# A change to a kernel

A Trainium2 kernel in raw Bass. Each change is traced through the code before it is run; then its result is given, and at the end why.

## The inputs

From the reference program:

~~~python
D_MODEL = 2048
BATCH = 1
SEQ = 256
DEPTH = 2
N_HEADS = 32
HEAD_DIM = 64
SWA_KV_HEADS = 4
SWA_WINDOW = 128
Q_BLOCK = 128
NSA_KV_HEADS = 4
CMP_LEN = 32
CMP_STRIDE = 16
CMP_HIDDEN = 512
SEL_LEN = 64
SEL_TOPK = 16
NSA_WINDOW = 512
D_FF = 5632
CONV_WIDTH = 3
RMS_EPS = 1e-6
MASK_VALUE = -1e30
FORCE_VALUE = 1e30
N_MIXERS = 2
N_SWA_LAYERS = (DEPTH + 1) // 2
N_NSA_LAYERS = DEPTH // 2
SWA_IN = N_HEADS * HEAD_DIM + 2 * SWA_KV_HEADS * HEAD_DIM
NSA_IN = N_HEADS * HEAD_DIM + 6 * NSA_KV_HEADS * HEAD_DIM + 3 * N_HEADS
F32 = jnp.float32
kernel_name = 'hybrid_swa_sink_nsa_convffn'
_drawn_inputs = setup_inputs
def setup_inputs(seed: int = 0) -> dict:
    key = jax.random.key(seed)
    ks = iter(jax.random.split(key, 32))
    def rnd(shape, scale):
        return jax.random.normal(next(ks), shape, jnp.float32) * scale
    HD = N_HEADS * HEAD_DIM
    return {
        'x': rnd((BATCH, SEQ, D_MODEL), 1.0),
        'norm_g': 1.0 + rnd((DEPTH, 4, D_MODEL), 0.02),
        'swa_w_in': rnd((N_SWA_LAYERS, D_MODEL, SWA_IN), D_MODEL ** -0.5),
        'swa_b_in': rnd((N_SWA_LAYERS, SWA_IN), 0.02),
        'swa_sinks': rnd((N_SWA_LAYERS, N_HEADS), 0.5),
        'swa_w_o': rnd((N_SWA_LAYERS, HD, D_MODEL), HD ** -0.5),
        'swa_b_o': rnd((N_SWA_LAYERS, D_MODEL), 0.02),
        'nsa_w_in': rnd((N_NSA_LAYERS, D_MODEL, NSA_IN), D_MODEL ** -0.5),
        'nsa_cmp_pe': rnd((N_NSA_LAYERS, 2, CMP_LEN, HEAD_DIM), 0.1),
        'nsa_cmp_w1': rnd((N_NSA_LAYERS, 2, CMP_LEN * HEAD_DIM, CMP_HIDDEN), (CMP_LEN * HEAD_DIM) ** -0.5),
        'nsa_cmp_b1': rnd((N_NSA_LAYERS, 2, CMP_HIDDEN), 0.02),
        'nsa_cmp_w2': rnd((N_NSA_LAYERS, 2, CMP_HIDDEN, HEAD_DIM), CMP_HIDDEN ** -0.5),
        'nsa_cmp_b2': rnd((N_NSA_LAYERS, 2, HEAD_DIM), 0.02),
        'nsa_w_o': rnd((N_NSA_LAYERS, HD, D_MODEL), HD ** -0.5),
        'ffn_w_gate': rnd((DEPTH, D_MODEL, D_FF), D_MODEL ** -0.5),
        'ffn_w_up': rnd((DEPTH, D_MODEL, D_FF), D_MODEL ** -0.5),
        'ffn_conv_w': rnd((DEPTH, CONV_WIDTH, D_FF), CONV_WIDTH ** -0.5),
        'ffn_conv_b': rnd((DEPTH, D_FF), 0.02),
        'ffn_w_down': rnd((DEPTH, D_FF, D_MODEL), D_FF ** -0.5),
    }
def setup_inputs(seed=0):
    import zlib
    import numpy as np
    out = dict(_drawn_inputs(seed))
    spreads = {}
    factors = {'nsa_cmp_b1': 6.862, 'nsa_cmp_b2': 4.131, 'ffn_conv_b': 3.557}
    for name, (base, spread) in spreads.items():
        noise = np.random.default_rng([zlib.crc32(name.encode()), seed]).standard_normal(out[name].shape)
        drawn = base * np.exp(spread * noise) if base else spread * noise
        out[name] = jnp.asarray(drawn.astype(out[name].dtype))
    for name, factor in factors.items():
        out[name] = (out[name] * factor).astype(out[name].dtype)
    return out
~~~

## The kernel

This version passes the check below. Parts that the changes do not touch are left out, as marked.

~~~python
from contextlib import ExitStack
import numpy as np
import concourse.bass as bass
from concourse import mybir
F32 = mybir.dt.float32
F32R = mybir.dt.float32r
ALU = mybir.AluOpType
ACT = mybir.ActivationFunctionType
P = 128
S = 256
D = 2048
F = 5632
# ... lines 13 to 15 left out
HPG = NH // GROUPS
KT = D // P
FT = F // P
UNIT = 512
UT = UNIT // P
NF = F // UNIT
CK = 2
CW = CK * UNIT
RING = 4
CH = KT // CK
CHF = FT // CK
FC = CK * P
# ... lines 28 to 34 left out
TT = S // P
NP = 16
KV0, Q0, O0, FF0, DN0 = 0, 1, 5, 9, 31
KC1, KS1, KW1, WK1, WV1, Q1, O1, FF1, DN1 = 35, 36, 37, 38, 39, 40, 44, 48, 70
# ... lines 39 to 46 left out
LAG = 2
# ... lines 48 to 53 left out
PAIR_ROWS = 2 * NP
STACK_ROWS = 3 * PAIR_ROWS
STACK_AFTER = {3: (0,), 5: (1,), 7: (2, 3)}
LAST_STACK_BEFORE = {3: (0,), 5: (1,), 7: (2,)}
# ... lines 58 to 74 stand in the diff
    return CH * u + (CHF - CH) * longer
CHUNKS = first_chunk(UNITS)
MIXED_AT = first_chunk(KS1)
def used_up(u, c=CH - 1):
# ... lines 79 to 81 left out
def end_of(u):
    if u in (O0, O1):
        return first_chunk(u) + 14
    if u in (DN0, DN0 + 2, DN1, DN1 + 2):
        return first_chunk(u) + first_done(u)
    return first_chunk(u + 1)
def is_down(u):
    return DN0 <= u < DN0 + 4 or u >= DN1
def down_chunks(u):
    return DOWN_ORDERS[u in (DN0 + 2, DN1 + 2)]
def first_done(u):
    return max(i for i, (k, c) in enumerate(down_chunks(u)) if k == 0) + 1
def fold_at(u, n):
    return down_chunks(u).index((0, FOLDED[n]))
def fold_of(u, i):
    for n in range(FOLDS):
# ... lines 98 to 117 left out
def pair_steps():
    per, slots = len(attention_pairs(0)), CH * UT
    last = (GROUPS - 1) * per
    final = 2 * (per + LAG + 1) - 1
# ... lines 122 to 131 left out
def block_steps():
    unit = CH * UT
# ... lines 134 to 155 left out
def block_pairs(b):
    first = (2 * HPG // 2 + 1) * (b // 4) + 1 + 2 * (b % 4)
# ... lines 158 to 165 left out
def build_program(nc, x, gains, stream, b_in, b_o, sinks, conv, pe, b1, w2, b2k, b2v, w_gates, out):
    with ExitStack() as ctx:
        def sb(name, shape, dt=F32, c=ctx):
            return c.enter_context(nc.sbuf_tensor(name, [P] + shape if isinstance(shape, list) else shape, dt))
        def sem(name):
            return ctx.enter_context(nc.semaphore(name))
        sets = [ctx.enter_context(nc.psum_tensor(f"set{i}", [P, UT, 512], F32)) for i in range(2)]
# ... lines 173 to 177 left out
        whi = sb("whi", [RING, CW], F32R)
        wlo = sb("wlo", [RING, CW], F32R)
# ... lines 180 to 182 left out
        with ExitStack() as c:
            fold_w = sb("fold_w", [4, UNIT], F32, c)
        with ExitStack() as c:
            fold_w_lo = sb("fold_w_lo", [4, UNIT], F32R, c)
# ... lines 187 to 201 left out
        conv_sb = sb("conv_sb", [2, NF, 4 * UT])
# ... lines 203 to 218 left out
        with ExitStack() as c:
            hs = sb("hs", [KT, 2 * S], F32R, c)
        with ExitStack() as c:
            with ExitStack() as c2:
                bo_rows = sb("bo_rows", [D], F32, c2)
            with ExitStack() as c2:
                fold_w_hi = sb("fold_w_hi", [4, UNIT], F32R, c2)
            sb("hold_bo", [D], F32, c)
            gain_rows = sb("gain_rows", [D], F32, c)
# ... lines 228 to 235 stand in the diff
            gate_in = sb("gate_in", [UT, S + 2], F32, c)
            gate = sb("gate", [UT, S], F32, c)
            cw = sb("cw", [UT, 4], F32, c)
# ... lines 239 to 249 stand in the diff
            with ExitStack() as c2:
                xT = sb("xT", [KT, S], F32, c2)
            with ExitStack() as c2:
                os_ = sb("os", [KT, 2 * S], F32R, c2)
            with ExitStack() as c2:
# ... lines 255 to 258 left out
            with ExitStack() as c2:
                qg = sb("qg", [UT, S], F32, c2)
            with ExitStack() as c2:
                block_f = sb("block_f", [KT, GROUPS * NC], F32, c2)
            with ExitStack() as c2:
                z_sb = sb("z_sb", [UNIT], F32, c2)
            sb("hold_q", [UT * S], F32, c)
            with ExitStack() as c2:
                k_raw = sb("k_raw", [2, 2, S], F32, c2)
                v_raw = sb("v_raw", [2, 2, S], F32, c2)
            with ExitStack() as c2:
# ... lines 270 to 275 left out
            with ExitStack() as c2:
# ... lines 277 to 286 left out
            with ExitStack() as c2:
                probs = sb("probs", [2, 2, 2, CAUSAL], F32, c2)
            with ExitStack() as c2:
# ... lines 290 to 299 left out
            with ExitStack() as c2:
                cmp_h = sb("cmp_h", [2, UT, GROUPS * NC], F32, c2)
                w2k_sb = sb("w2k_sb", [UT, P], F32, c2)
                w2v_sb = sb("w2v_sb", [UT, HD], F32, c2)
            with ExitStack() as c2:
                stack_c = sb("stack_c", [UT, S], F32R, c2)
                probs_c = sb("probs_c", [TT, HPG, NP], F32, c2)
# ... lines 307 to 312 stand in the diff
        h_hi_first, h_first = sem("h_hi_first"), sem("h_first")
        half_ready, evacuated = sem("half_ready"), sem("evacuated")
        const_in, late_in, filled = sem("const_in"), sem("late_in"), sem("filled")
        gains_in, rows_in, bo_in = sem("gains_in"), sem("rows_in"), sem("bo_in")
# ... lines 317 to 347 left out
        vc_rep_hi, turned_low = sem("vc_rep_hi"), sem("turned_low")
        v_parted, rows_merged, turned_masked = sem("v_parted"), sem("rows_merged"), sem("turned_masked")
        cmp_made, vc_rep_ready, v_staged, cmp_step = sem("cmp_made"), sem("vc_rep_ready"), sem("v_staged"), sem("cmp_step")
# ... lines 351 to 356 stand in the diff
        passed_dve, passed_pool = sem("passed_dve"), sem("passed_pool")
        out_ready, out_done = sem("out_ready"), sem("out_done")
        diag_part, last_x, out_turned, last_copied = sem("diag_part"), sem("last_x"), sem("out_turned"), sem("last_copied")
# ... lines 360 to 362 left out
        def items_before(layer, g=0):
# ... lines 364 to 417 left out
        def _(sp):
# ... lines 419 to 453 left out
            def fetch_down(u):
                for i, (k, c) in enumerate(down_chunks(u)):
# ... lines 456 to 459 left out
                    else:
                        sp.wait_ge(fold_w_made, 3 * (folds_before(u) + before + 1))
# ... lines 462 to 487 left out
        def _(pool):
# ... lines 489 to 495 left out
            nc.gpsimd.tensor_tensor(fold[:], ident[:, 0:HD], ident[:, HD:P], ALU.add).then_inc(filled, 1)
# ... lines 497 to 499 left out
            def step(ins):
                pool_sem[0] += 1
                ins.then_inc(made, 1)
                pool.wait_ge(made, pool_sem[0])
# ... lines 504 to 513 left out
            def bias_tables(layer):
# ... lines 515 to 522 left out
                if layer == 1:
# ... lines 524 to 545 left out
                    nc.gpsimd.tensor_tensor(own_pair[:], own_pair[:], own_head[:, 4:6], ALU.add).then_inc(cmp_made, 1)
# ... lines 547 to 566 left out
            for layer in range(2):
                if layer == 1:
                    pool.wait_ge(chunk_used, first_chunk(KC1))
                    nc.gpsimd.memset(blocks[0][:, :, :, GROUPS * NC:HD].bitcast(F32), 0.0).then_inc(pads_ready, 1)
                    nc.gpsimd.memset(blocks[1][:, :, :, GROUPS * NC:HD].bitcast(F32), 0.0).then_inc(pads_ready, 1)
                else:
                    pool.wait_ge(chunk_used, 2)
                if layer == 1:
                    pool.wait_ge(chunk_used, MIXED_AT + BLOCK_SPLITS[-1] + 1)
# ... lines 576 to 580 left out
                def normalize(m):
                    i, kind = pair_item(layer, m)
# ... lines 583 to 589 left out
                    for h, s in enumerate(pair_heads(layer, m)):
                        i, kind = attention_items(layer)[s]
                        if kind == "swa":
                            e = probs[:, b % 2, n, h, :]
                            nc.gpsimd.tensor_tensor(e[:, P:S], e[:, P:S], e[:, S:CAUSAL], ALU.add).then_inc(rows_merged, 1)
# ... lines 595 to 611 left out
                def next_bias(m):
# ... lines 613 to 615 left out
                    for h, s in enumerate(pair_heads(layer, m)):
                        i, kind = attention_items(layer)[s]
# ... lines 618 to 621 left out
                        t = bias_c[:].rearrange("p a b n -> p (a b n)") if kind == "cmp" else bias[:, i, :]
# ... lines 623 to 642 left out
                ff = FF0 if layer == 0 else FF1
                pool.wait_ge(chunk_used, first_chunk(ff))
                nc.gpsimd.tensor_copy(cw[:].rearrange("p a b -> p (a b)"), conv_sb[:, layer, 0, :]).then_inc(cw_ready, 1)
                with pool.Fori(1, NF) as f:
# ... lines 647 to 652 stand in the diff
            def chunk(c, last_c, g, slot, u, rhs, width, kt0, at, tile_before=None, spread=0):
                w = width
                for j in range(CK):
                    first, final = c == 0 and j == 0, c == last_c and j == CK - 1
                    r = rhs(kt0 + j)
                    def high(t):
                        cols = slice(j * UNIT + t * P, j * UNIT + (t + 1) * P)
                        return mm(sets[set_of(u)][:, t, 0:2 * w], whi[:, slot, cols], r, start=first, stop=final)
                    def low(t):
                        cols = slice(j * UNIT + t * P, j * UNIT + (t + 1) * P)
                        return mm(sets[set_of(u)][:, t, w:2 * w], wlo[:, slot, cols], r[:, 0:w], start=False, stop=False)
# ... lines 664 to 696 left out
                last.then_inc(chunk_used, 1)
            def unit(u, source, lp=None, width=S, waits=None, tile_before=None, after_chunk=None, spread=0, done=0):
                n = CH
                v = before_in_set(u)
                more_g, more_e = (lp[0] * lp[1], lp[0] * lp[2]) if lp else (0, 0)
                at = None if v is None else more_e + (UT * v + 1)
                for c in range(done, n):
                    g0 = first_chunk(u) + c
                    if waits:
                        waits(c)
                    chunk(c, n - 1, more_g + g0, g0 % RING, u, lambda kt: source[:, kt, :], width, CK * c, at,
                          tile_before, spread)
                    if after_chunk:
                        after_chunk(c)
            def token_chunk(u, k, source, c, g, tile_before=None):
# ... lines 712 to 716 left out
                for m, (j, t, i) in enumerate(turns):
# ... lines 718 to 727 left out
                    final = kt == CK * n - 1 and i == 2
# ... lines 729 to 732 left out
                ins.then_inc(chunk_used, 1)
# ... lines 734 to 738 left out
            def plain_down(u, k, c, g, first, last):
# ... lines 740 to 743 left out
                if first:
                    pe.wait_ge(evacuated, UT * (u - 1))
                pe.wait_ge(lo_ready, g + 1)
                for j, t, i in turns:
                    cols = slice(j * UNIT, (j + 1) * UNIT)
                    part = slice(S * (i == 2) + t * P, S * (i == 2) + (t + 1) * P)
                    w = wlo if i == 1 else whi
                    final = last and j == CK - 1 and i == 2
                    starts = first and j == 0 and i == 0
                    ins = mm(sets[0][:, CK * k + t, :], hid[:, CK * c + j, part], w[:, g % RING, cols], start=starts, stop=final)
                    if final and t == 0:
                        ins.then_inc(y_first, 1)
                ins.then_inc(chunk_used, 1)
            def folded_down(u, n, g):
                q = folds_before(u) + n
                kt = CK * FOLDED[n]
                first, final = n == 0, n == FOLDS - 1
                def product(bank, h_hi, h_lo, w_hi, w_lo, start, stop):
                    mm(bank, h_hi, w_hi, start=start, stop=False)
# ... lines 763 to 769 stand in the diff
                upper, lower = slice(0, UNIT), slice(UNIT, CW)
                if first:
                    pe.wait_ge(evacuated, UT * u)
                    if u in (DN0 + 2, DN1 + 2):
                        pe.wait_ge(shares_summed, 5 * (q // FOLDS))
# ... lines 775 to 782 stand in the diff
                share(2, 0, fold_w_hi[:, 0], fold_w_lo[:, 0]).then_inc(fold_used, 1)
                pe.wait_ge(fold_w_low, 2 * q + 2)
                share(1, 1, fold_w_hi[:, 2], fold_w_lo[:, 2]).then_inc(fold_used, 1)
                product(sets[0][:, 1, :], *tile(1, 1), fold_w_hi[:, 3], fold_w_lo[:, 3], False, False).then_inc(fold_used, 1)
            def add_shares(layer):
                pe.wait_ge(filled, 6)
                pe.wait_ge(share_low, TT * (layer + 1))
                for t in range(TT):
                    for part in (fold_w_hi, fold_w_lo):
                        mm(sets[0][:, CK + t, :], ident_r[:], part[:, t], start=False, stop=False)
            def down_pair(u, layer, between=None):
                order = down_chunks(u)
                held = len(order) - HELD
                for i, (k, c) in enumerate(order):
# ... lines 797 to 799 left out
                    if u in (DN0, DN1):
                        if i == 0:
                            pe.wait_ge(hid_ready, NF * layer + NF - 2)
                        elif c // 2 >= NF - 2:
                            pe.wait_ge(hid_ready, NF * layer + c // 2 + 1)
                    n = fold_of(u, i)
                    if n is None:
                        last = i + 1 in (first_done(u), len(order))
# ... lines 808 to 832 left out
            def last_chunks(u, k, source, held, between):
                for t in range(TT):
                    for m, (g, c) in enumerate(held):
# ... lines 836 to 838 left out
                        for j in range(CK):
# ... lines 840 to 842 left out
                            for i in range(3):
                                part = slice(S * (i == 2) + t * P, S * (i == 2) + (t + 1) * P)
                                w = wlo if i == 1 else whi
                                final = last and j == CK - 1 and i == 2
# ... lines 847 to 850 left out
                        if t == 1:
                            ins.then_inc(chunk_used, 1)
# ... lines 853 to 899 left out
            def first_chunks(n, u):
# ... lines 901 to 931 left out
                last.then_inc(chunk_used, 1)
# ... lines 933 to 941 left out
                last.then_inc(chunk_used, 1)
# ... lines 943 to 990 left out
            def attention(layer, host):
# ... lines 992 to 997 left out
                def scores(m, n):
                    i, kind = pair_item(layer, m)
# ... lines 1000 to 1043 left out
                def outputs(m, n):
                    i, kind = pair_item(layer, m)
# ... lines 1046 to 1108 left out
            def compress_chunk(u, c, g):
# ... lines 1110 to 1121 left out
                ins.then_inc(chunk_used, 1)
# ... lines 1123 to 1194 left out
            for layer in range(2):
                q0, o0, ff, dn = ((Q0, O0, FF0, DN0), (Q1, O1, FF1, DN1))[layer]
                n = 2 * layer
                if layer == 0:
# ... lines 1199 to 1202 left out
                    unit(KV0, hs, waits=h_waits(n))
                else:
                    first_chunks(n, KC1)
                    unit(KC1, hs, waits=h_waits(n), done=CK)
# ... lines 1207 to 1224 left out
                unit(ff, hs, waits=h_waits(n), done=CK)
# ... lines 1226 to 1247 left out
        def _(act):
            A = nc.scalar.activation
            def split(g0, more=0, turn=0):
                slot = g0 % RING
                act.wait_ge(raw_in[slot], turn + 16 * (g0 // RING + 1))
                if g0 >= RING:
                    act.wait_ge(chunk_used, more + (g0 - RING + 1))
                A(whi[:, slot, :], raw[:, slot, :], ACT.Copy).then_inc(hi_ready, 1)
            def loop_terms(lp):
                return (lp[0] * lp[1], lp[0] * (lp[1] // RING * 16), lp[0] * lp[2]) if lp else (0, 0, 0)
            def unit_first_half(u, lp=None, bias_of=None, scale=1.0, width=S, by_tile=False):
                more, _, more_e = loop_terms(lp)
                act.wait_ge(chunk_used, more + (first_chunk(u) + CH))
                st = set_of(u)
                if bias_of is None:
                    if scale == 1.0 and not by_tile:
                        A(half[:, st, :, 0:width], sets[st][:, :, 0:width], ACT.Copy).then_inc(half_ready, UT)
                    else:
                        for t in range(UT):
                            A(half[:, st, t, :], sets[st][:, t, 0:S], ACT.Copy, scale=scale).then_inc(half_ready, 1)
                else:
                    for t in range(UT):
                        A(half[:, st, t, :], sets[st][:, t, 0:S], ACT.Identity, bias=bias_of(t),
                          scale=scale).then_inc(half_ready, 1)
            def unit(u, evac, lp=None, done=RING, after_split=None, norm_next=False):
                more, turn, _ = loop_terms(lp)
                n = CH
                g0 = first_chunk(u)
                for c in range(done, n + (1 if norm_next else RING - 1)):
                    split(g0 + c, more, turn)
                    if after_split:
                        after_split(c)
                evac()
                if not norm_next:
                    split(g0 + n + RING - 1, more, turn)
            def fold_split(u, n):
# ... lines 1284 to 1301 stand in the diff
                split(g + CK + 1)
            def share_split(u):
                act.wait_ge(shares_summed, 5 * (folds_before(u) // FOLDS + 1))
                for t in range(TT):
                    A(fold_w_hi[:, t].rearrange("p (a f) -> p a f", a=CK), y[:, CH - CK:CH, t, :], ACT.Copy).then_inc(share_high, 1)
            def down_pair(u, evacs, norm_next=False):
                g0, n, done = first_chunk(u), len(down_chunks(u)), first_done(u)
                for i in range(RING, fold_at(u, 0)):
                    split(g0 + i)
                for f in range(FOLDS):
                    fold_split(u, f)
                for i in range(fold_at(u, FOLDS - 1) + RING, done + RING):
                    if norm_next and i == done + RING - 1:
# ... lines 1315 to 1317 left out
                for i in range(done + RING, n if u == DN1 + 2 else n + 1 if norm_next else n + RING - 1):
# ... lines 1319 to 1367 left out
            def split_first():
                for j in range(CK):
                    act.wait_ge((raw_first, raw_in[0])[j], 16)
                    A(whi[:, 0, j * UNIT:(j + 1) * UNIT], raw[:, 0, j * UNIT:(j + 1) * UNIT],
                      ACT.Copy).then_inc((hi_first, hi_ready)[j], 1)
# ... lines 1373 to 1413 left out
            def y_evac(u, n, k, tiles=(0, 1)):
                biased = O0 <= u < O0 + 4 or summed_apart(u)
                def evac():
                    for t in tiles:
                        act.wait_ge(y_first if t == 0 else chunk_used, 4 * n + k + 1 if t == 0 else end_of(u))
# ... lines 1419 to 1434 left out
            def attention(layer, host):
# ... lines 1436 to 1439 left out
                def copy_turned(m, h):
                    act.wait_ge(probs_turned, item(layer, m, h) + 1)
                    if pair_item(layer, m)[1] == "cmp":
# ... lines 1443 to 1445 left out
                        A(turned_c[:, 0, :], ps_turned[:, 0:S], ACT.Copy).then_inc(turned_copied, 1)
# ... lines 1447 to 1453 left out
                    A(turned[:, n, h, 0:wide], ps_turned[:, 0:wide], ACT.Copy).then_inc(turned_copied, 1)
                def copy_scores(m):
# ... lines 1456 to 1459 left out
                    A(scored_c[:], ps_scores[0][1][:, 0:S], ACT.Copy).then_inc(cmp_copied, 1)
                def exponents(m, h):
                    g, n = group_pair(layer, m)
                    i, kind = attention_items(layer)[attention_pairs(layer)[n][h]]
# ... lines 1464 to 1478 left out
                def pair_high(m):
# ... lines 1480 to 1482 left out
                    A(os_[:, g * 4 + p, 0:S], ps_o[:, 0:S], ACT.Copy).then_inc(o_hi_ready, 1)
                def twin_high(m):
                    act.wait_ge(o_ready, items_through(layer, m + 1))
                    A(os_[:, m:m + 2, 0:S], ps_o[:].rearrange("p (a s) -> p a s", a=2), ACT.Copy).then_inc(o_hi_ready, 2)
# ... lines 1487 to 1529 left out
            for layer in range(2):
                q0, o0, ff, dn = ((Q0, O0, FF0, DN0), (Q1, O1, FF1, DN1))[layer]
# ... lines 1532 to 1542 left out
                def block_high(n):
                    act.wait_ge(block_built, n + 1)
                    A(blocks[n][:, :, 0, 0:GROUPS * NC], block_f[:], ACT.Copy).then_inc(block_hi, 1)
                def gate_weights_high():
                    act.wait_ge(late_in, 64)
                    A(wg_split[:, :, 0, :], wg_raw[:], ACT.Copy).then_inc(wg_hi, 1)
                def copy_z(n):
                    act.wait_ge(chunk_used, used_up(WK1 + n))
# ... lines 1551 to 1554 left out
                    A(z_sb[:], sets[1][:, 3 * n, :], ACT.Copy).then_inc(z_ready, 1)
                def copy_gates():
                    act.wait_ge(gate_dot, 1)
                    A(gate_t[0:96, :], sets[1][0:96, 1, 0:S], ACT.Copy).then_inc(gate_half, 1)
# ... lines 1559 to 1566 left out
                def copy_values():
                    for w in range(2):
                        act.wait_ge(v_turned, 2 + w)
                        A(v_nat[:, w].rearrange("p a b -> p (a b)"), sets[1][:, 1 - w, :], ACT.Copy).then_inc(v_ready, 1)
                def after_values():
                    if layer == 0:
                        act.wait_ge(v_turned, 1)
                        A(v_nat[:, 0].rearrange("p a b -> p (a b)"), sets[1][:, 0, :], ACT.Copy).then_inc(v_ready, 1)
# ... lines 1575 to 1587 left out
                    A(vc_all[0:GROUPS * NC, :], ps_o[0:GROUPS * NC, 0:HD], ACT.Copy).then_inc(vc_ready, 1)
# ... lines 1589 to 1596 left out
                def copy_repeated():
                    act.wait_ge(vc_rep_done, 1)
                    A(vc_rep[:, 0, :], sets[1][:, 0, 0:GROUPS * HD], ACT.Copy).then_inc(vc_rep_hi, 1)
                def after_split(c):
# ... lines 1601 to 1628 left out
                else:
                    unit(q0, lambda: q_bias(q0), after_split=after_split)
# ... lines 1631 to 1635 left out
                act.wait_ge(chunk_used, first_chunk(o0))
# ... lines 1637 to 1641 left out
                output_pair(o0, [y_evac(o0 + k, n, k) for k in range(2)], attention(layer, GROUPS - 1))
                load_sqrt()
                for k in range(2, 4):
                    unit(o0 + k, y_evac(o0 + k, n, k, (0,) if k == 3 else (0, 1)), norm_next=k == 3)
# ... lines 1646 to 1652 stand in the diff
                    act.wait_ge(conv_step, f * 3 + (3 * NF * layer + 3))
                    A(gate[:], gate[:], ACT.Silu).then_inc(gate_ready, 1)
                    for c in range(CH, CH + RING - 1):
                        split(g0 + c, more, turn)
# ... lines 1657 to 1662 stand in the diff
                    ffn_pair(ff + 2, (f, 2 * CH, 2 * UT), f + 1)
                act.wait_ge(chunk_used, first_chunk(dn))
                act.dma_start(gain_rows[:], rows[n + 1].partition_broadcast(P)).then_inc(rows_in, 16)
                load_sqrt()
# ... lines 1667 to 1669 left out
            def copy_out(t, b, turned):
                act.wait_ge(out_turned, turned)
                A(out_f[:, 4 * b:4 * b + 4, t * P:(t + 1) * P], out_bank(t, b).rearrange("p (a s) -> p a s", s=P),
                  ACT.Copy).then_inc(out_ready, 1)
            for b in range(2):
                copy_out(0, b, b + 1)
            y_evac(DN1 + 3, 3, 3, (1,))()
# ... lines 1677 to 1681 left out
        def _(dve):
            V = nc.vector
            def split(g0, more=0):
                slot = g0 % RING
                dve.wait_ge(hi_ready, more + (g0 + 1))
                V.tensor_tensor(wlo[:, slot, :], raw[:, slot, :], whi[:, slot, :].bitcast(F32),
                                ALU.subtract).then_inc(lo_ready, 1)
            def loop_terms(lp):
                return (lp[0] * lp[1], lp[0] * lp[2]) if lp else (0, 0)
            def unit(u, evac, lp=None, done=RING, after_split=None, norm_next=False):
                more, _ = loop_terms(lp)
                n = CH
                g0 = first_chunk(u)
                for c in range(done, n + (1 if norm_next else RING - 1)):
                    split(g0 + c, more)
                    if after_split:
                        after_split(c)
                evac()
                if not norm_next:
                    split(g0 + n + RING - 1, more)
            def fold_split(u, n):
# ... lines 1703 to 1745 stand in the diff
                split(g + CK + 1)
            def sum_shares(u):
                k = 0 if u in (DN0, DN1) else 2
                done = 5 * (folds_before(u) // FOLDS)
# ... lines 1750 to 1753 left out
                dve.wait_ge(fold_used, 4 * (folds_before(u) + FOLDS))
                V.tensor_copy(part(k, 0), share(0)).then_inc(shares_summed, 1)
                dve.wait_ge(shares_summed, done + 1)
                V.tensor_tensor(part(k + 1, 0), share(1), part(k, 0), ALU.add).then_inc(shares_summed, 1)
                dve.wait_ge(shares_summed, done + 2)
                V.tensor_tensor(part(k, 1), share(3), part(k + 1, 0), ALU.add).then_inc(shares_summed, 1)
                dve.wait_ge(shares_summed, done + 3)
                V.tensor_tensor(part(k + 1, 1), share(2), part(k, 1), ALU.add).then_inc(shares_summed, 1)
                V.tensor_tensor(part(k + 1, 0), share(2), part(k + 1, 0), ALU.add).then_inc(shares_summed, 1)
            def share_split(u):
                for t in range(TT):
                    dve.wait_ge(share_high, TT * (u >= DN1) + t + 1)
                    V.tensor_tensor(fold_w_lo[:, t].rearrange("p (a f) -> p a f", a=CK), y[:, CH - CK:CH, t, :],
                                    fold_w_hi[:, t].bitcast(F32).rearrange("p (a f) -> p a f", a=CK),
                                    ALU.subtract).then_inc(share_low, 1)
            def down_pair(u, evacs, norm_next=False):
                g0, n, done = first_chunk(u), len(down_chunks(u)), first_done(u)
# ... lines 1771 to 1797 left out
            def token_sum(squares, squared, value):
                dve.wait_ge(squared, value)
                V.tensor_reduce(sq_total[:], squares[:], mybir.AxisListType.X, ALU.add).then_inc(total_sq, 1)
# ... lines 1801 to 1807 left out
            def part_of_y(n):
                V.tensor_reduce(y_part[:], sq_y[:, :, 0:3], mybir.AxisListType.X, ALU.add).then_inc(y_part_sum, 1)
                dve.wait_ge(y_part_sum, n + 1)
                V.tensor_scalar(y_part[:], y_part[:], 1.0 / D, EPS, ALU.mult, ALU.add).then_inc(y_part_ready, 1)
# ... lines 1812 to 1815 left out
            def low_of_part(n, gain, c, kt, t):
                k = CK * c + kt
                dve.wait_ge(h_hi_part, part_count(n, c, kt if (c, t) == (0, 1) else 1, t))
                V.scalar_tensor_tensor(hs[:, k, S + t * P:S + (t + 1) * P], turned_part(n, c, kt, t),
                                       g_sb[:, gain, k:k + 1], hs[:, k, t * P:(t + 1) * P].bitcast(F32),
                                       ALU.mult, ALU.subtract).then_inc(h_part, 1)
# ... lines 1822 to 1845 left out
            def split_first():
                for j in range(CK):
                    cols = slice(j * UNIT, (j + 1) * UNIT)
                    dve.wait_ge((hi_first, hi_ready)[j], 1)
                    V.tensor_tensor(wlo[:, 0, cols], raw[:, 0, cols], whi[:, 0, cols].bitcast(F32),
                                    ALU.subtract).then_inc((lo_first, lo_ready)[j], 1)
# ... lines 1852 to 1870 left out
            def after_q0_split(c):
# ... lines 1872 to 1884 left out
                if c == RING + 6:
                    dve.wait_ge(v_ready, 1)
                    V.tensor_tensor(v_nat[:, 0, 1, :], v_nat[:, 0, 1, :], v_nat[:, 0, 0, :], ALU.subtract).then_inc(v_parted, 1)
            def row_of_r(tiles):
                return rnorm[:].unsqueeze(1).to_broadcast([P, tiles, S])
            def bias_y(u, n, k, t):
                if is_down(u):
                    dve.wait_ge(shares_summed, 5 * (2 * (u >= DN1) + k // 2 + 1))
# ... lines 1893 to 1895 left out
                dve.wait_ge(y_first if t == 0 else chunk_used, 4 * n + k + 1 if t == 0 else end_of(u))
                V.tensor_tensor(y[:, CK * k:CK * (k + 1), t, :],
                                sets[0][:, CK * (k % 2) + t, :].rearrange("p (a f) -> p a f", a=CK), bias_row,
                                ALU.add).then_inc(evacuated, CK)
# ... lines 1900 to 1909 left out
            def y_evac(u, n, k):
                def evac():
# ... lines 1912 to 2021 left out
            def attention(layer, host):
# ... lines 2023 to 2026 left out
                def add_bias(m, h):
                    g, n = group_pair(layer, m)
                    i, kind = attention_items(layer)[attention_pairs(layer)[n][h]]
# ... lines 2030 to 2055 left out
                def reciprocals(m):
                    g = group_pair(layer, m)[0]
                    i, kind = pair_item(layer, m)
# ... lines 2059 to 2078 left out
                    if kind == "swa":
                        V.tensor_tensor(total[:, b], sums[:, b], sink_e[:, b], ALU.add).then_inc(total_ready, 2)
# ... lines 2081 to 2084 left out
                def turned_c_low(m):
                    dve.wait_ge(turned_copied, items_through(layer, m))
                    V.tensor_tensor(turned_c[:, 1, :], scored_c[:], turned_c[:, 0, :].bitcast(F32),
                                    ALU.subtract).then_inc(turned_low, 1)
                def pair_low(m):
# ... lines 2090 to 2093 left out
                    V.tensor_tensor(at_pair[:, S:2 * S], ps_o[:, 0:S], at_pair[:, 0:S].bitcast(F32),
                                    ALU.subtract).then_inc(o_read, 1)
                def twin_low(m):
                    dve.wait_ge(o_hi_ready, m + 2)
                    V.tensor_tensor(os_[:, m:m + 2, S:2 * S], ps_o[:].rearrange("p (a s) -> p a s", a=2),
                                    os_[:, m:m + 2, 0:S].bitcast(F32), ALU.subtract).then_inc(o_read, 2)
# ... lines 2100 to 2168 left out
            for layer in range(2):
                q0, o0, ff, dn = ((Q0, O0, FF0, DN0), (Q1, O1, FF1, DN1))[layer]
# ... lines 2171 to 2179 left out
                def block_low(n):
                    dve.wait_ge(block_hi, n + 1)
                    V.tensor_tensor(blocks[n][:, :, 1, 0:GROUPS * NC], block_f[:],
                                    blocks[n][:, :, 0, 0:GROUPS * NC].bitcast(F32), ALU.subtract).then_inc(block_ready, 1)
                def gate_weights_low():
                    dve.wait_ge(wg_hi, 1)
                    V.tensor_tensor(wg_split[:, :, 1, :], wg_raw[:], wg_split[:, :, 0, :].bitcast(F32),
                                    ALU.subtract).then_inc(wg_ready, 1)
                def read_kv(n):
                    dve.wait_ge(chunk_used, used_up((KS1, KW1)[n]))
# ... lines 2190 to 2194 left out
                def sum_gates():
                    dve.wait_ge(gate_half, 1)
                    V.tensor_tensor(gate_t[0:96, :], gate_t[0:96, :], sets[1][0:96, 1, S:2 * S], ALU.add).then_inc(gate_summed, 1)
                    dve.wait_ge(gate_summed, 1)
                    V.tensor_tensor(gate_t[0:96, :], gate_t[0:96, :], rnorm[0:96, :], ALU.mult).then_inc(gate_scaled, 1)
                def invert_gates():
                    dve.wait_ge(gate_exp, 1)
                    V.tensor_scalar(gates[:], gates[:], 1.0, None, ALU.add).then_inc(gate_plus, 1)
                    dve.wait_ge(gate_plus, 1)
                    V.reciprocal(gates[:], gates[:]).then_inc(gates_ready, 1)
                def repeated_low():
                    dve.wait_ge(vc_rep_hi, 1)
                    V.tensor_tensor(vc_rep[:, 1, :], sets[1][:, 0, 0:GROUPS * HD], vc_rep[:, 0, :].bitcast(F32),
                                    ALU.subtract).then_inc(vc_rep_ready, 1)
                def q_evac(u, halves=(0, 1)):
                    g = u - q0
                    for half_unit in halves:
                        if half_unit == 0:
                            dve.wait_ge(q_first, GROUPS * layer + g + 1)
                        else:
                            dve.wait_ge(chunk_used, first_chunk(u) + CH)
# ... lines 2216 to 2251 left out
                else:
                    unit(q0, lambda: q_evac(q0), after_split=after_q0_split)
                for g in range(GROUPS - 1):
                    attention_unit(q0 + 1 + g, lambda half_unit: q_evac(q0 + 1 + g, (half_unit,)), attention(layer, g))
                n = 2 * layer
                output_pair(o0, [y_evac(o0 + k, n, k) for k in range(2)], attention(layer, GROUPS - 1))
# ... lines 2258 to 2263 stand in the diff
                    scaled = f * 2 + 2 * NF * layer
                    def evac():
                        if first:
                            spread_to_rnorm(2 * layer + 1)
# ... lines 2268 to 2274 stand in the diff
                    dve.wait_ge(cw_ready, f + (NF * layer + 1))
                    for t in range(UT):
                        ins = V.tensor_scalar(gate[:, t, :], gate_in[:, t, 2:], cw[:, t, 2:3], cw[:, t, 3:4],
                                              ALU.mult, ALU.add)
                    ins.then_inc(conv_step, 1)
                    g0 = first_chunk(ff + 1)
                    for w in (1, 0):
                        split(g0 + RING + 1 - w, more)
                        dve.wait_ge(conv_step, steps + (2 - w))
                        for t in range(UT):
                            ins = V.scalar_tensor_tensor(gate[:, t, :], gate_in[:, t, w:w + S], cw[:, t, w:w + 1],
                                                         gate[:, t, :], ALU.mult, ALU.add)
# ... lines 2287 to 2291 left out
                    add_halves(ff + 1, lambda t: up[:, t, 2:], lp)
                    split(g0 + CH + RING - 1, more)
                    dve.wait_ge(evacuated, more_e + UT * (ff + 2))
                    V.tensor_tensor(up[:, :, 2:], up[:, :, 2:], row_of_r(UT), ALU.mult).then_inc(ffn_scaled, 1)
                    dve.wait_ge(ffn_scaled, scaled + 2)
                    dve.wait_ge(gate_ready, f + (NF * layer + 1))
                    V.tensor_tensor(gate[:], gate[:], up[:, :, 2:], ALU.mult).then_inc(hid_f, 1)
                    dve.wait_ge(hid_hi, f + (NF * layer + 1))
                    V.tensor_tensor(hid[:, bass.ds(f * UT, UT), S:2 * S], gate[:],
                                    hid[:, bass.ds(f * UT, UT), 0:S].bitcast(F32), ALU.subtract).then_inc(hid_ready, 1)
# ... lines 2302 to 2322 left out
    for layer in range(2):
# ... lines 2324 to 2358 left out
~~~

## The check

Each version is built for the chip and then run in the instruction-level simulator with its race detector on. The run must end, and the outputs must be finite and agree with the reference within bounds. A version can fail by a data race, a semaphore race, a deadlock, NaN or inf, wrong values, a read of memory that it has not written, or a refusal by the build. The simulator fills memory that was never written with NaN and refuses most reads of bytes that still belong to an earlier tile. The race detector takes semaphore waits and drains, with what follows from them, as order. Queue order serves between TensorE's matmuls and transposes, except in the row-tile case below; on another engine it does not order a compute instruction's write after an earlier compute instruction's read, whatever the distance. It also counts as data races, when nothing orders them, two engines on one PSUM bank and 32-partition quadrant, reads included; two matmuls from different row tiles of one tiling mode into one bank and quadrant; and two Pool instructions in which different Q7 cores both read or both write the same 16 partitions, the cores being counted from each operand's start partition. A wait on an engine's compute instruction covers its earlier compute instructions. Most reads of SBUF or PSUM bytes last written under another tensor's name are refused, padding included.

## Change 1, to the kernel above

~~~diff
--- before.py
+++ after.py
@@ -58,17 +58,18 @@
 LAST_STACK_AFTER = {7: (3,)}
 BLOCK_SPLITS = (8, 10, 12, 14)
 FIRST_PRODUCTS = 10
-FOLDED = (4, 7, 10, 13, 16, 19)
-FOLDS = len(FOLDED)
+FOLDS = 9
+FOLDED = tuple(CK * q + 1 for q in range(FOLDS))
+MADE = NF - 1
 PLAIN = [c for c in range(CHF) if c not in FOLDED]
 def down_order(lead):
     order = [(k, c) for k in range(CK) for c in PLAIN[:lead[k]]]
     for q, c in enumerate(FOLDED):
         order += [(0, c), (1, c)]
         if q < FOLDS - 1:
-            order += [(k, PLAIN[lead[k] + 2 * q + m]) for m in range(2) for k in range(CK)]
-    return order + [(k, c) for k in range(CK) for c in PLAIN[lead[k] + 2 * (FOLDS - 1):]]
-DOWN_ORDERS = down_order((5, 3)), down_order((4, 2))
+            order += [(k, PLAIN[lead[k] + q]) for k in range(CK)]
+    return order + [(k, c) for k in range(CK) for c in PLAIN[lead[k] + FOLDS - 1:]]
+DOWN_ORDERS = down_order((4, 2)), down_order((3, 1))
 OUT_PARTS = [(0, 0), (0, 1), (0, 2), (0, 3), (1, 0), (1, 1), (1, 2), (1, 3)]
 def first_chunk(u):
     longer = min(max(u - DN0, 0), 4) + min(max(u - DN1, 0), 4)
@@ -228,8 +229,8 @@
             with ExitStack() as c2:
                 y = sb("y", [CH, TT, FC], F32, c2)
             with ExitStack() as c2:
-                sb("under_hid_sum", [CH // 2, TT, FC], F32, c2)
-                hid_sum = sb("hid_sum", [CK, S], F32, c2)
+                sb("under_sums", [CH // 2, TT, FC], F32, c2)
+                sums_in = sb("sums_in", [2, 2, 4, P], F32R, c2)
         sb("hold_h", [KT * 2 * S], F32R)
         with ExitStack() as c:
             hid = sb("hid", [FT, 2 * S], F32R, c)
@@ -239,11 +240,15 @@
         with ExitStack() as c:
             sb("under_squares", [FT, 2 * S], F32, c)
             unread = sb("unread", [TT, UNIT], F32, c)
-            fold_h_hi = sb("fold_h_hi", [4, P], F32R, c)
+        with ExitStack() as c:
+            sb("under_sums_made", [FT - 2, 2 * S], F32, c)
             with ExitStack() as c2:
-                fold_h = sb("fold_h", [4, P], F32, c2)
+                sums_both = sb("sums_both", [2, 4, P], F32R, c2)
+            sums_hi = sb("sums_hi", [4, P], F32R, c)
             with ExitStack() as c2:
-                fold_h_lo = sb("fold_h_lo", [4, P], F32R, c2)
+                sums_f = sb("sums_f", [4, P], F32, c2)
+            with ExitStack() as c2:
+                sums_lo = sb("sums_lo", [4, P], F32R, c2)
         with ExitStack() as c:
             out_f = sb("out_f", [KT, S], F32, c)
         with ExitStack() as c:
@@ -307,6 +312,7 @@
                 turned_c = sb("turned_c", [2, S], F32R, c2)
                 scored_c = sb("scored_c", [S], F32, c2)
         rows = nc.dram_tensor("rows", [5, D], F32, kind="Internal").ap()
+        sums_kept = nc.dram_tensor("sums_kept", [2 * MADE, P, 2, 4, P], F32R, kind="Internal").ap()
         raw_in = [sem(f"raw_in{i}") for i in range(RING)]
         hi_ready, lo_ready, chunk_used = sem("hi_ready"), sem("lo_ready"), sem("chunk_used")
         raw_first, hi_first, lo_first = sem("raw_first"), sem("hi_first"), sem("lo_first")
@@ -351,6 +357,8 @@
         stacked = sem("stacked")
         fold_w_made, fold_w_high, fold_w_low = sem("fold_w_made"), sem("fold_w_high"), sem("fold_w_low")
         fold_h_step, fold_h_made, fold_h_high, fold_h_low = sem("fold_h_step"), sem("fold_h_made"), sem("fold_h_high"), sem("fold_h_low")
+        sums_stored = sem("sums_stored")
+        sums_loaded = [sem(f"sums_loaded{i}") for i in range(2)]
         fold_used, shares_summed = sem("fold_used"), sem("shares_summed")
         share_high, share_low = sem("share_high"), sem("share_low")
         summed, ffn_scaled = sem("summed"), sem("ffn_scaled")
@@ -647,6 +655,15 @@
                     pool.wait_ge(conv_step, f * 3 + layer * 3 * NF)
                     nc.gpsimd.tensor_copy(cw[:].rearrange("p a b -> p (a b)"),
                                           conv_sb[:, layer, f, :]).then_inc(cw_ready, 1)
+                    pool.wait_ge(fold_h_low, f + MADE * layer)
+                    pool.dma_start(sums_kept[bass.ds(f + (MADE * layer - 1), 1)].rearrange("o p h a b -> p (o h) a b"),
+                                   sums_both[:]).then_inc(sums_stored, 16)
+                pool.wait_ge(sums_stored, 16 * MADE * (layer + 1))
+                pool.wait_ge(chunk_used, first_chunk(DN1 if layer else DN0))
+                for q in range(2 * FOLDS * layer, 2 * FOLDS * (layer + 1)):
+                    if q % (2 * FOLDS) > 1:
+                        pool.wait_ge(fold_used, 4 * (q - 1))
+                    pool.dma_start(sums_in[:, q % 2], sums_kept[MADE * layer + q % FOLDS]).then_inc(sums_loaded[q % 2], 16)
         @block.tensor
         def _(pe):
             mm = nc.tensor.matmul
@@ -763,7 +780,7 @@
                     mm(bank, h_hi, w_lo, start=False, stop=False)
                     return mm(bank, h_lo, w_hi, start=False, stop=stop)
                 def share(b, i, w_hi, w_lo):
-                    return product(sets[1][:, b, :], fold_h_hi[:, i], fold_h_lo[:, i], w_hi, w_lo, first, final)
+                    return product(sets[1][:, b, :], sums_in[:, q % 2, 0, i], sums_in[:, q % 2, 1, i], w_hi, w_lo, first, final)
                 def tile(j, t):
                     return hid[:, kt + j, t * P:(t + 1) * P], hid[:, kt + j, S + t * P:S + (t + 1) * P]
                 a, b = g % RING, (g + 1) % RING
@@ -775,8 +792,8 @@
                 pe.wait_ge(lo_ready, g + CK)
                 product(sets[1][:, 0, :], *tile(0, 0), whi[:, a, upper], wlo[:, a, upper], first, final)
                 product(sets[0][:, 0, :], *tile(1, 0), whi[:, a, lower], wlo[:, a, lower], False, False)
-                pe.wait_ge(fold_h_low, q + 1)
-                product(sets[0][:, 2, :], fold_h_hi[:, 3], fold_h_lo[:, 3], whi[:, b, lower], wlo[:, b, lower],
+                pe.wait_ge(sums_loaded[q % 2], 16 * (q // 2 + 1))
+                product(sets[0][:, 2, :], sums_in[:, q % 2, 0, 3], sums_in[:, q % 2, 1, 3], whi[:, b, lower], wlo[:, b, lower],
                         False, False).then_inc(chunk_used, CK)
                 pe.wait_ge(fold_w_low, 2 * q + 1)
                 share(3, 2, fold_w_hi[:, 1], fold_w_lo[:, 1]).then_inc(fold_used, 1)
@@ -1284,18 +1301,13 @@
                 q = folds_before(u) + n
                 g = first_chunk(u) + fold_at(u, n)
                 a, b = g % RING, (g + 1) % RING
-                if n > 0:
-                    split(g - CK)
-                    split(g - 1)
-                act.wait_ge(fold_h_made, q + 1)
-                A(fold_h_hi[:], fold_h[:], ACT.Copy).then_inc(fold_h_high, 1)
-                act.wait_ge(fold_w_made, 3 * q + 1)
-                A(fold_w_hi[:, 0:2], fold_w[:, 0:2], ACT.Copy).then_inc(fold_w_high, 1)
                 act.wait_ge(raw_in[a], 16 * (g // RING + 1))
                 act.wait_ge(raw_in[b], 16 * ((g + 1) // RING + 1))
                 act.wait_ge(chunk_used, g - RING + CK)
                 A(whi[:, b, UNIT:CW], raw[:, b, UNIT:CW], ACT.Copy)
                 A(whi[:, a, :], raw[:, a, :], ACT.Copy).then_inc(hi_ready, CK)
+                act.wait_ge(fold_w_made, 3 * q + 1)
+                A(fold_w_hi[:, 0:2], fold_w[:, 0:2], ACT.Copy).then_inc(fold_w_high, 1)
                 act.wait_ge(fold_w_made, 3 * q + 3)
                 A(fold_w_hi[:, 2:4], fold_w[:, 2:4], ACT.Copy).then_inc(fold_w_high, 1)
                 split(g + CK)
@@ -1646,7 +1658,12 @@
                 prenorm(2 * layer + 1, 4 * layer + 2, ff)
                 def ffn_pair(ff, lp, f, first=False):
                     more, turn, _ = loop_terms(lp)
-                    unit(ff, lambda: unit_first_half(ff, lp), lp, done=CH if first else RING)
+                    def sums_high(c):
+                        if c == RING + 4:
+                            act.wait_ge(fold_h_made, f + MADE * layer)
+                            A(sums_hi[:], sums_f[:], ACT.Copy).then_inc(fold_h_high, 1)
+                    unit(ff, lambda: unit_first_half(ff, lp), lp, done=CH if first else RING,
+                         after_split=None if first else sums_high)
                     g0 = first_chunk(ff + 1)
                     for c in range(RING, CH):
                         split(g0 + c, more, turn)
@@ -1657,6 +1674,8 @@
                     unit_first_half(ff + 1, lp)
                     split(g0 + CH + RING - 1, more, turn)
                     act.wait_ge(hid_f, f + (NF * layer + 1))
+                    if not first:
+                        act.wait_ge(sums_stored, f * 16 + 16 * MADE * layer)
                     A(hid[:, bass.ds(f * UT, UT), 0:S], gate[:], ACT.Copy).then_inc(hid_hi, 1)
                 ffn_pair(ff, None, 0, True)
                 with act.Fori(0, NF - 1) as f:
@@ -1703,43 +1722,24 @@
                 q = folds_before(u) + n
                 g = first_chunk(u) + fold_at(u, n)
                 a, b = g % RING, (g + 1) % RING
-                kt = CK * FOLDED[n]
-                h11, h21 = hid_sum[:, 0, 0:P], hid_sum[:, 0, P:S]
-                h12, h22 = hid_sum[:, 1, 0:P], hid_sum[:, 1, P:S]
                 w11, w21 = raw[:, a, 0:UNIT], raw[:, a, UNIT:CW]
                 quarters = raw[:, a:a + CK, :].rearrange("p s (j f) -> p (s j) f", j=CK)
                 if q > 0:
-                    dve.wait_ge(fold_h_made, q)
-                V.tensor_tensor(hid_sum[:], hid[:, kt:kt + CK, 0:S].bitcast(F32), hid[:, kt:kt + CK, S:2 * S].bitcast(F32),
-                                ALU.add).then_inc(fold_h_step, 1)
-                if n > 0:
-                    split(g - CK)
-                    split(g - 1)
-                if q > 0:
-                    dve.wait_ge(fold_used, 4 * (q - 1) + 3)
-                dve.wait_ge(fold_h_step, 3 * q + 1)
-                V.tensor_tensor(fold_h[:, 0], h21, h22, ALU.add).then_inc(fold_h_step, 1)
-                V.tensor_tensor(fold_h[:, 2], h11, h21, ALU.subtract)
-                dve.wait_ge(fold_h_step, 3 * q + 2)
-                V.tensor_tensor(fold_h[:, 1], fold_h[:, 0], h11, ALU.subtract).then_inc(fold_h_step, 1)
-                dve.wait_ge(fold_h_step, 3 * q + 3)
-                V.tensor_tensor(fold_h[:, 3], h12, fold_h[:, 1], ALU.subtract).then_inc(fold_h_made, 1)
+                    dve.wait_ge(fold_used, 4 * (q - 1) + 2)
                 dve.wait_ge(raw_in[a], 16 * (g // RING + 1))
                 dve.wait_ge(raw_in[b], 16 * ((g + 1) // RING + 1))
                 V.tensor_tensor(fold_w[:, 0:2], quarters[:, 2:4], quarters[:, 0:3:2], ALU.subtract).then_inc(fold_w_made, 1)
-                dve.wait_ge(fold_h_high, q + 1)
-                V.tensor_tensor(fold_h_lo[:], fold_h[:], fold_h_hi[:].bitcast(F32), ALU.subtract).then_inc(fold_h_low, 1)
                 if q > 0:
                     dve.wait_ge(fold_used, 4 * q)
                 dve.wait_ge(fold_w_made, 3 * q + 1)
                 V.tensor_tensor(fold_w[:, 2], fold_w[:, 1], w11, ALU.add).then_inc(fold_w_made, 1)
                 dve.wait_ge(fold_w_made, 3 * q + 2)
                 V.tensor_tensor(fold_w[:, 3], w21, fold_w[:, 2], ALU.subtract).then_inc(fold_w_made, 1)
-                dve.wait_ge(fold_w_high, 2 * q + 1)
-                V.tensor_tensor(fold_w_lo[:, 0:2], fold_w[:, 0:2], fold_w_hi[:, 0:2].bitcast(F32), ALU.subtract).then_inc(fold_w_low, 1)
                 dve.wait_ge(hi_ready, g + CK)
                 V.tensor_tensor(wlo[:, b, UNIT:CW], raw[:, b, UNIT:CW], whi[:, b, UNIT:CW].bitcast(F32), ALU.subtract)
                 V.tensor_tensor(wlo[:, a, :], raw[:, a, :], whi[:, a, :].bitcast(F32), ALU.subtract).then_inc(lo_ready, CK)
+                dve.wait_ge(fold_w_high, 2 * q + 1)
+                V.tensor_tensor(fold_w_lo[:, 0:2], fold_w[:, 0:2], fold_w_hi[:, 0:2].bitcast(F32), ALU.subtract).then_inc(fold_w_low, 1)
                 dve.wait_ge(fold_w_high, 2 * q + 2)
                 V.tensor_tensor(fold_w_lo[:, 2:4], fold_w[:, 2:4], fold_w_hi[:, 2:4].bitcast(F32), ALU.subtract).then_inc(fold_w_low, 1)
                 split(g + CK)
@@ -2258,6 +2258,24 @@
                 for k in range(2, 4):
                     unit(o0 + k, y_evac(o0 + k, n, k), norm_next=k == 3)
                 norms(n, o0 + 3, 4 * layer + 2, ff)
+                def sum_step(f):
+                    q = f + (MADE * layer - 1)
+                    g11, g21 = gate[:, CK, 0:P], gate[:, CK, P:S]
+                    g12, g22 = gate[:, CK + 1, 0:P], gate[:, CK + 1, P:S]
+                    def step(c):
+                        if c == RING:
+                            V.tensor_tensor(sums_f[:, 0], g21, g22, ALU.add).then_inc(fold_h_step, 1)
+                            V.tensor_tensor(sums_f[:, 2], g11, g21, ALU.subtract)
+                        if c == RING + 1:
+                            dve.wait_ge(fold_h_step, q * 2 + 1)
+                            V.tensor_tensor(sums_f[:, 1], sums_f[:, 0], g11, ALU.subtract).then_inc(fold_h_step, 1)
+                        if c == RING + 2:
+                            dve.wait_ge(fold_h_step, q * 2 + 2)
+                            V.tensor_tensor(sums_f[:, 3], g12, sums_f[:, 1], ALU.subtract).then_inc(fold_h_made, 1)
+                        if c == RING + 5:
+                            dve.wait_ge(fold_h_high, q + 1)
+                            V.tensor_tensor(sums_lo[:], sums_f[:], sums_hi[:].bitcast(F32), ALU.subtract).then_inc(fold_h_low, 1)
+                    return step
                 def ffn_pair(ff, lp, f, first=False):
                     more, more_e = loop_terms(lp)
                     steps = f * 3 + 3 * NF * layer
@@ -2268,7 +2286,7 @@
                             V.memset(gate_in[:, :, 0:2], 0.0).then_inc(cleared, 1)
                             dve.wait_ge(cleared, 1 + layer)
                         add_halves(ff, lambda t: gate_in[:, t, 2:], lp)
-                    unit(ff, evac, lp, done=CH if first else RING)
+                    unit(ff, evac, lp, done=CH if first else RING, after_split=None if first else sum_step(f))
                     dve.wait_ge(evacuated, more_e + UT * (ff + 1))
                     V.tensor_tensor(gate_in[:, :, 2:], gate_in[:, :, 2:], row_of_r(UT), ALU.mult).then_inc(ffn_scaled, 1)
                     dve.wait_ge(ffn_scaled, scaled + 1)
~~~

### Trace

1. Hunks in order.
   - Constants: FOLDS 6→9, FOLDED = (1,3,…,17), MADE = 10, and a new `down_order` with one plain chunk per half between folds.
   - `hid_sum` (over `y`) becomes `sums_in` [2,2,4,P] F32R.
   - `fold_h*` (over `hid`) becomes `sums_both`, `sums_hi`, `sums_f` and `sums_lo`.
   - New DRAM `sums_kept`; new semaphores `sums_stored` and `sums_loaded[2]`.
   - Pool: one store of `sums_both` per loop trip, then loads into `sums_in`.
   - PE: fold operands come from `sums_in`, with a wait on `sums_loaded`.
   - ACT: `fold_split` is reordered; `sums_high` is added; there is a wait on `sums_stored` before `hid` is written.
   - DVE: `fold_split` loses the sums; `sum_step` makes them in the ffn loop.

2. Chunk order. CHF = 44/2 = 22, so PLAIN has 13 entries: 0,2,…,16,18,19,20,21.
   - Lead (4,2): 6 lead chunks, 18 fold chunks and 16 between make 40. Then k=0 has PLAIN[12:], one chunk, and k=1 has PLAIN[10:], three. The total is 44 and first_done is 41.
   - Lead (3,1): 4+34 = 38, then 2 and 4 chunks. The total is 44 and first_done is 40.
   - The old orders also give 41 and 40, so `end_of` does not move.

3. Does `raw[:, a:a+CK]` stay inside the ring?
   - first_chunk(DN0) = 248, DN0+2 = 264+28 = 292, DN1 = 560+56 = 616, DN1+2 = 576+84 = 660. All are 0 mod 4.
   - Fold n sits at 6+4n or 4+4n, so a = 2 or 0 and b = a+1 ≤ 3. It stays inside.
   - With only two plain chunks between folds, the closing `split(g + CK)` and `split(g + CK + 1)` cover both. The removed `split(g - CK)` and `split(g - 1)` would have covered the other two of the old four.
   - After the last fold (38), splits resume at 42 = 38+RING, so none is skipped.

4. fold_w and its in-place low part. `fold_w` and `fold_w_lo` are taken from the same freed stack position.
   - For q>0, `fold_w[:, 0:2]` waits `fold_used` 4(q-1)+2. That is reached after PE's shares on fold_w indices 1 and 0, which themselves waited `fold_w_low` 2(q-1)+1.
   - `fold_w[:, 2]` waits 4q.
   - `fold_w_lo[:, 0:2]` is written after DVE has waited `fold_w_made` 3q+2 (the read of `fold_w[:, 1]` is over) and `fold_w_high` 2q+1 (ACT's read is over).
   - These are ordered. SP's fetch conditions are partly left out, so raw refilling cannot be fully checked; the shown `fold_w_made` wait keeps its threshold of 3 per fold.

5. `sum_step` values. Chunk 2q+1 means K-tiles 4q+2 and 4q+3, which are tiles 2 and 3 of unit q, and the code uses `gate[:, CK]` and `gate[:, CK + 1]`.
   - In trip f=1, `gate` still holds unit 0's product, because the new `V.tensor_scalar(gate…)` comes after `unit`. At f=10 it holds unit 9's.
   - Before trip f, DVE waited `hid_hi` for f-1, which ACT gives after `hid_f`. The reads of `gate` are therefore ordered after its writer.
   - The sums are s0 = g21+g22, s2 = g11−g21, s1 = s0−g11 and s3 = g12−s1. These equal the removed formulas up to the source now being the unsplit gate.

6. Semaphore counts in the loop. Per trip `fold_h_step` gets 2 and `fold_h_made`, `fold_h_high` and `fold_h_low` get 1.
   - Layer 0, f=1: q=0, waits 1 and 2, then `fold_h_high` 1. f=5: q=4, waits 9 and 10. f=10: q=9, waits 19 and 20.
   - Layer 1, f=1: q=10, waits 21 and 22.
   - ACT waits `fold_h_made` f+10·layer after split 8, which DVE issues after split 6. DVE's low part comes after split 9, later than ACT's copy. Trips run c = 4..10, so all of 4, 5, 6, 8 and 9 occur. No cycle.

7. Can the next trip overwrite sums still being stored? ACT waits `sums_stored` 16f before `hid_hi`, and DVE waits `hid_hi` before the next trip. So `sums_f` and `sums_hi` are not rewritten until the DMA has landed. That same wait protects the last trip, in which hid tiles 42 and 43 cover these bytes: 42·2048 = 86016, plus 4096 = 90112, exactly `hid`.

8. Pool loads. `sums_in[:, q % 2]` for q waits `fold_used` 4(q-1), which is the end of fold q-2. The first two of a layer wait on `chunk_used`.
   - PE's `sums_loaded[q % 2]` target is 16(q//2+1): q=0 gives 16, q=9 gives 80 on slot 1 (q=1,3,5,7,9), q=17 gives 144. They agree.
   - `sums_in` occupies bytes 8192 to 16384 of `y`. Where `sum_shares` places its parts is left out, so that overlay is not settled here.
   - DMA dtypes are F32R on both sides, and it is issued from GpSimd. The Trainium skill's DMA page says a float32r destination always counts as a cast and that only the GpSimd path may cast, so this is legal.

9. Who writes the bytes that the store reads, and under what name? The allocation is
   `with ExitStack() as c2: sums_both = sb("sums_both", [2, 4, P], F32R, c2)`, closed at once, followed by
   `sums_hi = sb("sums_hi", [4, P], F32R, c)` and then, in separate inner stacks, `sums_f` and `sums_lo`.
   - With base X, `sums_both` is X..X+4096, `sums_hi` is X..X+2048, and `sums_f` and `sums_lo` are both X+2048..X+4096. The intent is that `sums_both` is a joint view of high and low.
   - Writers: `A(sums_hi[:], sums_f[:], ACT.Copy)` writes the first half under the name sums_hi. `V.tensor_tensor(sums_lo[:], …)` writes the second half under sums_lo.
   - No printed line writes `sums_both`. Its only use is `pool.dma_start(sums_kept[…], sums_both[:])`.
   - The check says most reads of bytes last written under another tensor's name are refused. At f=1 in layer 0 the DMA waits `fold_h_low` 1, so both halves were just written, as sums_hi and sums_lo, and are read as sums_both.
   - Could the address differ, making this harmless? Then the bytes would not have been written as `sums_both` at all, and the read would fail the same rule.
   - Is `sums_f`/`sums_lo` itself clean? `sums_f` is read by ACT and DVE before `sums_lo` overwrites it, and next trip it is rewritten as `sums_f` before being read. So only the joint view breaks the rule.

10. Remaining point: `rearrange("o p h a b -> p (o h) a b")` merges a size-1 dim with h. Whether the builder accepts the grouping is not shown, so this is a small build risk.

11. Weighing. Orders, counts and ring slots close. The store of `sums_both` in the first trip of the layer-0 ffn loop reads bytes owned by `sums_hi` and `sums_lo`. This is met on every schedule, before any down unit runs. The `y` overlay and the rearrange are only possible faults. The forecast is a refused read of another tensor's bytes at that DMA.

Verdict before the run: it reads memory that it has not written, or goes out of bounds (chance of passing: 14 in 100).

### Result

The version read memory that it had not written, or went out of bounds.

~~~text
RuntimeError: Attempt to read data for sbuf tensor sums_both (id: 59) accessed memory that's potentially conflicting with
  - sums_hi (line 170, 
~~~

## Trying a fix

Step 9 already found this fault. The message, cut after `sums_hi (line 170, `, refuses the read of `sums_both` (id 59) by the Pool store, since `sums_hi` last wrote its lower half. The high and low writes must carry the name `sums_both`; `sums_f` stays an overlay of the upper half.

~~~diff
--- before.py
+++ after.py
@@ -245,9 +245,7 @@
             with ExitStack() as c2:
                 sums_both = sb("sums_both", [2, 4, P], F32R, c2)
-            sums_hi = sb("sums_hi", [4, P], F32R, c)
+            sb("under_sums_f", [4, P], F32, c)
             with ExitStack() as c2:
                 sums_f = sb("sums_f", [4, P], F32, c2)
-            with ExitStack() as c2:
-                sums_lo = sb("sums_lo", [4, P], F32R, c2)
         with ExitStack() as c:
             out_f = sb("out_f", [KT, S], F32, c)
@@ -1662,5 +1660,5 @@
                         if c == RING + 4:
                             act.wait_ge(fold_h_made, f + MADE * layer)
-                            A(sums_hi[:], sums_f[:], ACT.Copy).then_inc(fold_h_high, 1)
+                            A(sums_both[:, 0], sums_f[:], ACT.Copy).then_inc(fold_h_high, 1)
                     unit(ff, lambda: unit_first_half(ff, lp), lp, done=CH if first else RING,
                          after_split=None if first else sums_high)
@@ -2275,5 +2273,6 @@
                         if c == RING + 5:
                             dve.wait_ge(fold_h_high, q + 1)
-                            V.tensor_tensor(sums_lo[:], sums_f[:], sums_hi[:].bitcast(F32), ALU.subtract).then_inc(fold_h_low, 1)
+                            V.tensor_tensor(sums_both[:, 1], sums_f[:], sums_both[:, 0].bitcast(F32),
+                                            ALU.subtract).then_inc(fold_h_low, 1)
                     return step
                 def ffn_pair(ff, lp, f, first=False):
~~~

All 4096 bytes that the store reads are now last written as `sums_both`, by ACT in the lower half and DVE in the upper. `sums_f` is written afresh and read before the low part replaces it. Addresses, counts and waits stay as traced. The remaining risk is a fault that the first store hid, chiefly the larger `sums_in` over `y`, whose other uses are partly left out. A pass is the likelier outcome. Chance of passing: 77 in 100.

The patched version passed the check.

The run confirms that the store, the `sums_in` overlay and the DMA `rearrange` pass in the simulator; the patched version was not run on a chip. The patch only quiets the check: engines, addresses, values and waits are those of the failing version, and nothing of the change is given up. No other printed line read a joint view of separately named tensors. No run tested one hunk alone.

## Why change 1 failed

The rule that decides the case comes from the stated check: most reads of bytes last written under another tensor's name are refused. It goes by the owner of the bytes, so equal addresses and a semaphore wait do not satisfy it. Before the change no joint view was read: `fold_h_hi` and `fold_h_lo` were written and read under their own names.

Only the checker objects, as far as the code shows: the store waits `fold_h_low`, which follows both writes, and reads exactly the intended bytes. The failing version was not run on a chip.

The trace in hindsight. The forecast was right, and step 9 decided it. Step 7's total, "42·2048 = 86016, plus 4096 = 90112, exactly `hid`", holds: a hid tile is 2·256 float32 values, 2048 bytes, and 44·2048 is 90112. Step 1 has one false remark, that the old `fold_h*` lay over `hid`: `under_squares`, of `hid`'s own size, and then `unread` stood before them, so they lay past its end, and only the new sums lie over `hid`. The forecast did not rest on it. The patched version settles the doubts of step 8 about the overlay on `y` and of step 10 about the rearrange, for build and simulator, since it leaves both unchanged. Steps 4 and 8 rested partly on left-out lines, as they said.

To carry over. When a change adds a joint view over separately named SBUF tensors, check that the bytes it reads were written under the view's own name; slices of one tensor keep a single owner where stacked allocations at the same address do not.
